# Output projection through w_out moved to split float32r products, with its weight slots, rounding steps and expert prefetch order rearranged

A Trainium2 kernel in raw Bass, reviewed for correctness before it was run.

## The reference

~~~python
import math
import jax, jax.numpy as jnp
from jax import lax
import numpy as np
D_MODEL = 1024
BATCH = 1
SEQ = 256
DEPTH = 1
N_BRANCH = 4
BRANCH_W = D_MODEL // 4
HEAD_DIM = 64
POOL_WINDOWS = (2, 4, 8, 16)
POOL_GROUP = BRANCH_W // len(POOL_WINDOWS)
FOX_HEADS = BRANCH_W // HEAD_DIM
DSA_HEADS = BRANCH_W // HEAD_DIM
IDX_HEADS = 4
IDX_DIM = 64
DSA_TOPK = 256
CONV_W = 31
CONV_CH = BRANCH_W
N_GROUPS = 4
EXPERTS_PER_GROUP = 4
N_EXPERTS = N_GROUPS * EXPERTS_PER_GROUP
TOP_K_INNER = 2
D_FF_EXPERT = D_MODEL // 2
Q_BLOCK = 128
LN_EPS = 1e-5
NEG_INF = -1e30
DEEPNORM_ALPHA = (2.0 * DEPTH) ** 0.25
DEEPNORM_BETA = (8.0 * DEPTH) ** -0.25
SPLIT_SIZES = (
    BRANCH_W,
    FOX_HEADS * HEAD_DIM,
    FOX_HEADS * HEAD_DIM,
    FOX_HEADS * HEAD_DIM,
    FOX_HEADS,
    DSA_HEADS * HEAD_DIM,
    HEAD_DIM,
    HEAD_DIM,
    IDX_HEADS * IDX_DIM,
    IDX_DIM,
    IDX_HEADS,
    2 * CONV_CH,
    N_BRANCH * D_MODEL,
)
P_TOTAL = sum(SPLIT_SIZES)
kernel_name = "hybrid_pool_fox_dsa_conv_hmoe_deepnorm"
def layer_norm(x, g, b):
    xf = x.astype(jnp.float32)
    mu = jnp.mean(xf, axis=-1, keepdims=True)
    var = jnp.mean(jnp.square(xf - mu), axis=-1, keepdims=True)
    return ((xf - mu) * lax.rsqrt(var + LN_EPS) * g + b).astype(x.dtype)
def split_columns(p):
    outs, off = [], 0
    for n in SPLIT_SIZES:
        outs.append(p[..., off:off + n])
        off += n
    return outs
def pool_mixer(v, pool_w, pool_scale):
    B, S, C = v.shape
    vf = v.astype(jnp.float32)
    cs = jnp.cumsum(vf, axis=1)
    pos = jnp.arange(1, S + 1, dtype=jnp.float32)
    outs = []
    for g, w in enumerate(POOL_WINDOWS):
        sl = slice(g * POOL_GROUP, (g + 1) * POOL_GROUP)
        csg = cs[..., sl]
        lag = jnp.pad(csg, ((0, 0), (w, 0), (0, 0)))[:, :S]
        cnt = jnp.minimum(pos, float(w))[None, :, None]
        outs.append((csg - lag) / cnt - vf[..., sl])
    pooled = jnp.stack(outs, axis=2).astype(v.dtype)
    mixed = jnp.einsum('bsgc,gcd->bsgd', pooled, pool_w).reshape(B, S, C)
    return mixed * pool_scale
def fox_attention(q, k, v, f_logit):
    B, S, H, Dh = q.shape
    nb = S // Q_BLOCK
    scale = HEAD_DIM ** -0.5
    c = jnp.cumsum(jax.nn.log_sigmoid(f_logit.astype(jnp.float32)), axis=1)
    c_k = c.transpose(0, 2, 1)
    qb = q.reshape(B, nb, Q_BLOCK, H, Dh).swapaxes(0, 1)
    cb = c.reshape(B, nb, Q_BLOCK, H).swapaxes(0, 1)
    kpos = jnp.arange(S)
    def block(args):
        qi, ci, start = args
        qpos = start + jnp.arange(Q_BLOCK)
        s = jnp.einsum('bqhd,bkhd->bhqk', qi, k).astype(jnp.float32) * scale
        s = s + ci.transpose(0, 2, 1)[..., None] - c_k[:, :, None, :]
        s = jnp.where(kpos[None, :] <= qpos[:, None], s, NEG_INF)
        p = jax.nn.softmax(s, axis=-1).astype(v.dtype)
        return jnp.einsum('bhqk,bkhd->bqhd', p, v)
    out = lax.map(block, (qb, cb, jnp.arange(nb) * Q_BLOCK))
    return out.swapaxes(0, 1).reshape(B, S, H * Dh)
def dsa_attention(q, k, v, q_idx, k_idx, w_idx):
    B, S, H, Dh = q.shape
    nb = S // Q_BLOCK
    topk = min(DSA_TOPK, S // 4)
    scale = HEAD_DIM ** -0.5
    slopes = jnp.asarray([2.0 ** (-8.0 * (h + 1) / DSA_HEADS) for h in range(DSA_HEADS)],
                         dtype=jnp.float32)
    qb = q.reshape(B, nb, Q_BLOCK, H, Dh).swapaxes(0, 1)
    qib = q_idx.reshape(B, nb, Q_BLOCK, IDX_HEADS, IDX_DIM).swapaxes(0, 1)
    wib = w_idx.reshape(B, nb, Q_BLOCK, IDX_HEADS).swapaxes(0, 1)
    kpos = jnp.arange(S)
    gather = jax.vmap(lambda a, i: a[i])
    def block(args):
        qi, qii, wi, start = args
        qpos = start + jnp.arange(Q_BLOCK)
        rel = jax.nn.relu(jnp.einsum('bqhd,bkd->bqhk', qii, k_idx).astype(jnp.float32))
        score = jnp.einsum('bqhk,bqh->bqk', rel, wi.astype(jnp.float32))
        score = jnp.where(kpos[None, None, :] <= qpos[None, :, None], score, NEG_INF)
        _, idx = lax.top_k(score, topk)
        k_sel = gather(k, idx)
        v_sel = gather(v, idx)
        logits = jnp.einsum('bqhd,bqkd->bhqk', qi, k_sel).astype(jnp.float32) * scale
        dist = (qpos[None, :, None] - idx).astype(jnp.float32)
        logits = logits - slopes[None, :, None, None] * dist[:, None]
        valid = (idx <= qpos[None, :, None])[:, None]
        logits = jnp.where(valid, logits, NEG_INF)
        p = jax.nn.softmax(logits, axis=-1).astype(v.dtype)
        return jnp.einsum('bhqk,bqkd->bqhd', p, v_sel)
    out = lax.map(block, (qb, qib, wib, jnp.arange(nb) * Q_BLOCK))
    return out.swapaxes(0, 1).reshape(B, S, H * Dh)
def conv_module(a, conv_dw, conv_b, ln_g, ln_b):
    C = CONV_CH
    h = a[..., :C] * jax.nn.sigmoid(a[..., C:])
    y = lax.conv_general_dilated(h, conv_dw[:, None, :].astype(h.dtype), window_strides=(1,),
                                 padding=((CONV_W - 1, 0),),
                                 dimension_numbers=('NWC', 'WIO', 'NWC'),
                                 feature_group_count=C) + conv_b
    return jax.nn.silu(layer_norm(y, ln_g, ln_b))
def hier_moe(x, rg, rg_b, re, re_b, wg, wu, wd):
    B, S, D = x.shape
    t = x.reshape(-1, D)
    pg = jax.nn.softmax((t @ rg).astype(jnp.float32) + rg_b, axis=-1)
    pg_top, g_idx = lax.top_k(pg, 1)
    le = ((t @ re).astype(jnp.float32) + re_b).reshape(-1, N_GROUPS, EXPERTS_PER_GROUP)
    le = jnp.take_along_axis(le, g_idx[:, :, None], axis=1)[:, 0]
    pe_top, e_idx = lax.top_k(jax.nn.softmax(le, axis=-1), TOP_K_INNER)
    pe_top = pe_top / jnp.sum(pe_top, axis=-1, keepdims=True)
    gate = pg_top * pe_top
    expert_id = g_idx * EXPERTS_PER_GROUP + e_idx
    combine = jnp.sum(jax.nn.one_hot(expert_id, N_EXPERTS, dtype=jnp.float32) * gate[..., None],
                      axis=1)
    out = jnp.zeros(t.shape, jnp.float32)
    for e in range(N_EXPERTS):
        h = jax.nn.silu(t @ wg[e]) * (t @ wu[e])
        out = out + combine[:, e:e + 1] * (h @ wd[e]).astype(jnp.float32)
    return out.astype(x.dtype).reshape(B, S, D)
def setup_inputs(seed: int = 0) -> dict:
    key = jax.random.key(seed)
    ks = jax.random.split(key, 32)
    L, D = DEPTH, D_MODEL
    f32 = jnp.float32
    nrm = lambda k, shape, s: (jax.random.normal(k, shape, f32) * s)
    return {
        "x": nrm(ks[0], (BATCH, SEQ, D), 1.0),
        "ln_in_g": 1.0 + nrm(ks[1], (D,), 0.05),
        "ln_in_b": nrm(ks[2], (D,), 0.05),
        "w_in": nrm(ks[3], (L, D, P_TOTAL), D ** -0.5),
        "b_forget": 3.0 + nrm(ks[4], (L, FOX_HEADS), 0.5),
        "b_gate": nrm(ks[5], (L, N_BRANCH * D), 0.1),
        "pool_w": nrm(ks[6], (L, len(POOL_WINDOWS), POOL_GROUP, POOL_GROUP), POOL_GROUP ** -0.5),
        "pool_scale": 1.0 + nrm(ks[7], (L, BRANCH_W), 0.1),
        "conv_dw": nrm(ks[8], (L, CONV_W, CONV_CH), CONV_W ** -0.5),
        "conv_b": nrm(ks[9], (L, CONV_CH), 0.02),
        "conv_ln_g": 1.0 + nrm(ks[10], (L, CONV_CH), 0.05),
        "conv_ln_b": nrm(ks[11], (L, CONV_CH), 0.05),
        "w_branch": nrm(ks[12], (L, N_BRANCH, BRANCH_W, D), BRANCH_W ** -0.5),
        "w_out": nrm(ks[13], (L, D, D), D ** -0.5 * DEEPNORM_BETA),
        "ln1_g": 1.0 + nrm(ks[14], (L, D), 0.05),
        "ln1_b": nrm(ks[15], (L, D), 0.05),
        "router_g": nrm(ks[16], (L, D, N_GROUPS), D ** -0.5),
        "router_g_b": nrm(ks[17], (L, N_GROUPS), 0.01),
        "router_e": nrm(ks[18], (L, D, N_EXPERTS), D ** -0.5),
        "router_e_b": nrm(ks[19], (L, N_EXPERTS), 0.01),
        "expert_w_gate": nrm(ks[20], (L, N_EXPERTS, D, D_FF_EXPERT), D ** -0.5),
        "expert_w_up": nrm(ks[21], (L, N_EXPERTS, D, D_FF_EXPERT), D ** -0.5),
        "expert_w_down": nrm(ks[22], (L, N_EXPERTS, D_FF_EXPERT, D), D_FF_EXPERT ** -0.5 * DEEPNORM_BETA),
        "ln2_g": 1.0 + nrm(ks[23], (L, D), 0.05),
        "ln2_b": nrm(ks[24], (L, D), 0.05),
    }
def reference(x, ln_in_g, ln_in_b, w_in, b_forget, b_gate, pool_w, pool_scale, conv_dw, conv_b,
              conv_ln_g, conv_ln_b, w_branch, w_out, ln1_g, ln1_b, router_g, router_g_b,
              router_e, router_e_b, expert_w_gate, expert_w_up, expert_w_down, ln2_g, ln2_b):
    B, S, D = x.shape
    h = layer_norm(x, ln_in_g, ln_in_b)
    for l in range(DEPTH):
        (pool_v, fq, fk, fv, ff, dq, dk, dv, iq, ik, iw, conv_in, gate) = split_columns(h @ w_in[l])
        br_a = pool_mixer(pool_v, pool_w[l], pool_scale[l])
        br_b = fox_attention(fq.reshape(B, S, FOX_HEADS, HEAD_DIM),
                             fk.reshape(B, S, FOX_HEADS, HEAD_DIM),
                             fv.reshape(B, S, FOX_HEADS, HEAD_DIM),
                             ff + b_forget[l])
        br_c = dsa_attention(dq.reshape(B, S, DSA_HEADS, HEAD_DIM), dk, dv,
                             iq.reshape(B, S, IDX_HEADS, IDX_DIM), ik, iw)
        br_d = conv_module(conv_in, conv_dw[l], conv_b[l], conv_ln_g[l], conv_ln_b[l])
        branches = jnp.stack([br_a, br_b.astype(br_a.dtype), br_c.astype(br_a.dtype),
                              br_d.astype(br_a.dtype)], axis=2)
        up = jnp.einsum('bsnc,ncd->bsnd', branches, w_branch[l])
        g = jax.nn.sigmoid(gate.reshape(B, S, N_BRANCH, D) + b_gate[l].reshape(N_BRANCH, D))
        mixed = jnp.sum(g * up, axis=2) @ w_out[l]
        h = layer_norm(DEEPNORM_ALPHA * h + mixed, ln1_g[l], ln1_b[l])
        moe = hier_moe(h, router_g[l], router_g_b[l], router_e[l], router_e_b[l],
                       expert_w_gate[l], expert_w_up[l], expert_w_down[l])
        h = layer_norm(DEEPNORM_ALPHA * h + moe, ln2_g[l], ln2_b[l])
    return h
_drawn_inputs = setup_inputs
def setup_inputs(seed=0):
    import zlib
    import numpy as np
    out = dict(_drawn_inputs(seed))
    spreads = {}
    factors = {'b_forget': 37.096,
     'b_gate': 3.403,
     'conv_b': 5.38,
     'conv_ln_g': 3.383,
     'conv_ln_b': 5.323,
     'router_g_b': 24.32,
     'router_e_b': 24.201}
    for name, (base, spread) in spreads.items():
        noise = np.random.default_rng([zlib.crc32(name.encode()), seed]).standard_normal(out[name].shape)
        drawn = base * np.exp(spread * noise) if base else spread * noise
        out[name] = __import__('jax').numpy.asarray(drawn.astype(out[name].dtype))
    for name, factor in factors.items():
        out[name] = (out[name] * factor).astype(out[name].dtype)
    return out
~~~

## The kernel before

This version passed the check below.

Parts that the change does not touch are left out, as marked.

~~~python
import concourse.bass as bass
from concourse import mybir
from contextlib import ExitStack
def hybrid_trunk_kernel(nc: bass.Bass, a: dict, out: bass.AP):
    F32 = mybir.dt.float32
    I32 = mybir.dt.int32
    ALU = mybir.AluOpType
    ACT = mybir.ActivationFunctionType
    AX = mybir.AxisListType
    P = 128
    T, D = a["x"].shape[1], a["x"].shape[2]
    TB = T // P
    KC = D // P
    HALF = 512
    BW = D // 4
    DH = 64
    NH = BW // DH
    CONV_W = a["conv_dw"].shape[1]
    PADC = CONV_W - 1
    PADP = 16
    NB = 4
    NG = a["router_g"].shape[2]
    NE = a["router_e"].shape[2]
    EPG = NE // NG
    DFF = a["expert_w_gate"].shape[3]
    FC = DFF // P
    PAIRS = NE // 2
    BODY = 4
    CAP = 64
    PASSES = T // CAP
    TOPK = min(256, T // 4)
    ROUNDS = TOPK // 8
    NEG = -1e30
    TAKEN = -3e38
    EPS = 1e-5
    ALPHA = 2.0 ** 0.25
    SCALE = float(DH) ** -0.5
    SLOPES = [2.0 ** (-8.0 * (h + 1) / NH) for h in range(NH)]
    WINDOWS = (2, 4, 8, 16)
    sizes = dict(pool=BW, fq=BW, fk=BW, fv=BW, ff=NH, dq=BW, dk=DH, dv=DH, iq=BW, ik=DH, iw=NH,
                 conv=2 * BW, gate=NB * D)
    col, at = {}, 0
    for name, n in sizes.items():
# ... lines 44 to 47 left out
    w_br = a["w_branch"][0].rearrange("n (k p) d -> p (n k) d", p=P)
    w_out = a["w_out"][0].rearrange("(k p) d -> p k d", p=P)
    e_gate = a["expert_w_gate"][0].rearrange("e (k p) f -> p e k f", p=P)
    e_up = a["expert_w_up"][0].rearrange("e (k p) f -> p e k f", p=P)
# ... lines 52 to 66 left out
    NROW = at
    NIN = 2 * KC
    ctx = ExitStack()
    with ctx:
        def sb(name, shape, dt=F32):
            return ctx.enter_context(nc.sbuf_tensor(name, shape, dt))
        def sem(name):
            return ctx.enter_context(nc.semaphore(name))
        SLOTS = 6
        RING = 8
        with ExitStack() as rooms:
            rounded = [rooms.enter_context(nc.sbuf_tensor(f"rounded{i}", [P, KC * HALF], mybir.dt.float32r))
                       for i in range(SLOTS)]
        ring = sb("ring", [P, RING, KC * HALF])
        gates = sb("gates", [P, 2, KC * HALF])
        gflat = gates[:, :, :].rearrange("p a n -> p (a n)")
        xflat = ring[:, SLOTS:RING, :].rearrange("p a n -> p (a n)")
        place = {0: 0, 1: KC * HALF, 2: 0, 3: 0}
        def early(part, shape, rows=P):
            n = 1
            for d in shape:
                n *= d
            at = place[part]
            place[part] += n
            assert place[part] <= (1 if part == 0 else 2) * KC * HALF
# ... lines 92 to 96 left out
            return v
        hT = sb("hT", [P, KC, T])
        hn = sb("hn", [P, TB, D])
        work = sb("work", [P, TB, D])
# ... lines 101 to 129 left out
        convy = early(3, [2, T])
        brT = early(3, [NB, 2, T])
        fs = sb("fs", [P, 6, TB, NH])
        lsb = early(0, [TB, NH, P])
# ... lines 134 to 163 left out
        acc = hn
        bank = ctx.enter_context(nc.psum_tensor("bank", [P, 8, HALF], F32))
        def pair_bank(i):
            return bank[:, i:i + 2, :].rearrange("p a (j k) -> p (a j) k", j=2)
        s_x = [sem(f"x_loaded{t}") for t in range(TB)]
        s_vin = sem("ln_in_rows_loaded")
        s_vr = sem("other_vector_rows_loaded")
        s_bf = sem("forget_bias_loaded")
        s_small = sem("small_params_loaded")
        s_slot = [sem(f"slot{i}_loaded") for i in range(RING)]
        s_lnp = sem("ln_params_loaded")
        s_bg = [sem(f"bgate{i}_loaded") for i in range(2)]
        s_wout = [sem(f"w_out{i}_loaded") for i in range(2)]
        s_const = sem("constants_built")
        s_ppad = sem("pool_rows_padded")
        s_idf = sem("identity_built")
        s_vT = sem("vector_rows_turned")
        s_vcol = sem("vector_columns_ready")
        s_var = sem("row_variance_ready")
        s_std = sem("row_std_ready")
        s_z = sem("x_normalised")
        s_xT = sem("x_turned")
        s_hTa = sem("hT_by_scalar")
        s_hTd = sem("hT_by_vector")
        s_hn = sem("hn_ready")
        UNITS = ["iq", "ik", "misc", "dq", "dk", "fq", "fk", "fv", "pool", "convb", "conva"]
        s_unit = sem("unit_projected")
        s_uout = {u: sem(f"{u}_out_of_psum") for u in UNITS}
        s_gate = sem("gate_projected")
        s_hThi = sem("hT_rounded")
        s_hTlo = sem("hT_rest_rounded")
# ... lines 195 to 225 left out
        s_up = sem("branch_projected")
        s_mix = sem("branch_merged")
        s_mT = sem("merged_turned")
        s_mTo = sem("merged_turned_out")
        s_o = sem("output_projected")
        s_y1 = sem("residual_added")
        s_z1 = sem("layer1_normalised")
# ... lines 233 to 267 left out
        m_acc = sem("residual_sum_begun_or_added_to")
        s_dch = sem("vector_chain")
        s_pch = sem("gpsimd_chain")
        s_ach = sem("scalar_chain")
        s_shift = sem("last_mean_over_std_ready")
        s_zlast = sem("last_half_block_normalised")
        s_fin = sem("output_rows_ready")
        s_fin2 = sem("last_half_block_ready")
        s_out = sem("output_stored")
        block = ctx.enter_context(nc.Block())
        FRONT = {"s_idx": (0, 1), "s_dsa": (1, 3), "s_fox": (2, 1), "s_val": (3, 2), "s_conv": (4, 1),
                 "g0": (5, 1), "g1": (2, 1), "g2": (4, 1), "g3": (5, 1), "g4": (2, 1), "g5": (4, 1),
                 "g6": (5, 1), "g7": (2, 1), "wb0": (4, 1), "wb1": (5, 1)}
        SLOT = {name: s for name, (s, _) in FRONT.items()}
        FIRST = [0] * RING
        LOADED, BEFORE, last_in = {}, {}, {}
        for name, (s, transfers) in FRONT.items():
            FIRST[s] += 16 * transfers
            LOADED[name] = FIRST[s]
            BEFORE[name] = last_in.get(s)
            last_in[s] = name
        def slot(name, cols=HALF):
            return ring[:, SLOT[name], 0:KC * cols].rearrange("p (k n) -> p k n", n=cols)
        def loaded(eng, name):
            eng.wait_ge(s_slot[SLOT[name]], LOADED[name])
        def rounded_slot(s):
            return rounded[s][:, :].rearrange("p (k n) -> p k n", n=HALF)
        hT_part = [rounded[0][:, i * KC * T:(i + 1) * KC * T].rearrange("p (k t) -> p k t", t=T)
                   for i in range(2)]
        QUARTER = KC * HALF // 4
        def tile_part(t, i):
            return 1 + 2 * (t % 2) if i == 0 else SLOT[f"g{t}"]
        IDXC, DSAC = BW + DH, BW + 2 * DH + 2 * NH
        USED = {"s_idx": (s_unit, 2), "s_dsa": (s_unit, 5), "s_fox": (s_unit, 7), "s_val": (s_unit, 9),
                "s_conv": (s_unit, 11)}
        USED.update({f"g{t}": (s_gate, 2 * t + 2) for t in range(8)})
        USED.update({f"wb{q}": (s_up, 8 * q + 8) for q in range(2)})
        def slot_free(eng, name):
            if BEFORE[name]:
                eng.wait_ge(*USED[BEFORE[name]])
        def expert_slot(s):
            return ring[:, s, :].rearrange("p (e k n) -> p e k n", e=2, n=HALF)
        def expert_part(pair, part):
            e, h = slice(2 * pair, 2 * pair + 2), part % 2
            if part < 4:
                return (e_gate, e_up)[part // 2][:, e, h * FC:(h + 1) * FC, :]
            return e_down[:, e, :, h * HALF:(h + 1) * HALF]
        PART_USED = (m_g0, m_g, m_u0, m_u, m_y0, m_y)
        def load_part(eng, s, pair, part):
            src = expert_part(pair, part)
            for e in range(2):
                eng.dma_start(expert_slot(s)[:, e], src[:, e]).then_inc(s_slot[s], 8 * 2)
        @block.sync
        def _(sp):
            for t in range(TB):
                sp.dma_start(work[:, t, :], x_v[:, t, :]).then_inc(s_x[t], 16)
            sp.dma_start(slot("s_idx", IDXC), w_in[:, :, col["iq"]:col["iq"] + IDXC])\
                .then_inc(s_slot[0], 16)
            d = slot("s_dsa", DSAC)
            n = BW + 2 * DH
            sp.dma_start(d[:, :, 0:n], w_in[:, :, col["dq"]:col["dq"] + n]).then_inc(s_slot[1], 16)
            sp.dma_start(d[:, :, n:n + NH], w_in[:, :, col["iw"]:col["iw"] + NH]).then_inc(s_slot[1], 16)
            sp.dma_start(d[:, :, n + NH:n + 2 * NH], w_in[:, :, col["ff"]:col["ff"] + NH])\
                .then_inc(s_slot[1], 16)
            sp.dma_start(slot("s_fox"), w_in[:, :, col["fq"]:col["fq"] + 2 * BW]).then_inc(s_slot[2], 16)
            v = slot("s_val")
            sp.dma_start(v[:, :, 0:BW], w_in[:, :, col["pool"]:col["pool"] + BW]).then_inc(s_slot[3], 16)
            sp.dma_start(v[:, :, BW:2 * BW], w_in[:, :, col["fv"]:col["fv"] + BW]).then_inc(s_slot[3], 16)
            sp.dma_start(slot("s_conv"), w_in[:, :, col["conv"]:col["conv"] + 2 * BW])\
                .then_inc(s_slot[4], 16)
            def load_bgate(t):
                dq, n = divmod(t, NB)
                if t >= 2:
                    sp.wait_ge(s_gbias, t - 1)
# ... lines 342 to 344 left out
            for t in range(8):
                dq, n = divmod(t, NB)
                slot_free(sp, f"g{t}")
                c = col["gate"] + n * D + dq * HALF
                sp.dma_start(slot(f"g{t}"), w_in[:, :, c:c + HALF]).then_inc(s_slot[SLOT[f"g{t}"]], 16)
                if t:
                    load_bgate(t - 1)
            load_bgate(7)
            for dq in range(2):
                slot_free(sp, f"wb{dq}")
                sp.dma_start(slot(f"wb{dq}"), w_br[:, :, dq * HALF:(dq + 1) * HALF])\
                    .then_inc(s_slot[SLOT[f"wb{dq}"]], 16)
            def load_w_out(j):
                sp.wait_ge(s_mix, 2 * NB * (j + 1))
                sp.dma_start(gates[:, j, :].rearrange("p (k n) -> p k n", n=HALF),
                             w_out[:, :, j * HALF:(j + 1) * HALF]).then_inc(s_wout[j], 16)
            sp.wait_ge(s_gate, 14)
            load_part(sp, 1, 0, 1)
            sp.wait_ge(s_gate, 16)
            load_part(sp, 0, 0, 0)
            load_part(sp, 3, 0, 3)
            load_w_out(0)
            load_part(sp, 2, 0, 2)
            sp.wait_ge(*USED["wb0"])
            load_part(sp, 4, 0, 4)
            load_w_out(1)
            sp.wait_ge(*USED["wb1"])
            load_part(sp, 5, 0, 5)
            for e in range(RING - SLOTS):
                load_part(sp, SLOTS + e, 1, e)
            def load_pairs(body, half, first):
                for n in range(first, BODY * 6):
                    pair, part = divmod(n, 6)
                    before, bpart = divmod(n - RING + BODY * 6, 6)
                    sp.wait_ge(PART_USED[bpart], body * BODY + before - BODY + 1)
                    load_part(sp, n % RING, half * BODY + pair, part)
            load_pairs(0, 0, RING)
            load_pairs(1, 1, 0)
            sp.wait_ge(s_np, 1)
            npass = sp.value_load(npass_i[0:1, 0:1], min_val=1, max_val=PASSES)
            with sp.If(npass > 1):
                with sp.Fori(1, npass) as again:
                    for half in range(2):
# ... lines 388 to 396 left out
        def _(pool):
# ... lines 398 to 416 left out
            for g, w in enumerate(WINDOWS):
                r = slice(DH * (g % 2), DH * (g % 2) + DH)
                link(pool.tensor_scalar(rcnt[r, g // 2, :], disti[r, :], float(w), None, ALU.min))
            link(pool.iota(disti[:, 0:CAP], [[1, CAP]], base=0, channel_multiplier=0))
# ... lines 421 to 439 left out
            pool.wait_ge(s_xT, TB)
            pool.wait_ge(s_hn, TB)
            pool.memset(poolv[:, :, 0:PADP], 0.0)
            pool.memset(pooled[0][:, :, 0:PADP], 0.0)
            pool.memset(pooled[1][:, :, 0:PADP], 0.0).then_inc(s_ppad, 1)
            for t in range(8):
                dq, nb = divmod(t, NB)
                pool.wait_ge(s_bg[t % 2], 16 * (t // 2 + 1))
                pool.wait_ge(s_gout, 2 * (t + 1))
                g = gates[:, dq, :].rearrange("p (t n c) -> p t n c", t=TB, n=NB)[:, :, nb, :]
                pool.tensor_tensor(g, g, bgate[:, t % 2, :].unsqueeze(1).broadcast_to([P, TB, HALF]),
                                   ALU.add).then_inc(s_gbias, 1)
            pool.wait_ge(s_lnp, 64)
            for t in range(TB):
                pool.wait_ge(s_zT, t + 1)
                affine(t, work, s_h1)
            pool.wait_ge(s_lnp, 96)
            pool.wait_ge(s_zlast, 1)
            o = work[:, 1, HALF:D]
            link(pool.tensor_tensor(o, o, lnp[:, 0, HALF:D], ALU.mult))
            pool.tensor_tensor(o, o, lnp[:, 1, HALF:D], ALU.add).then_inc(s_fin2, 1)
        @block.scalar
        def _(act):
            nln = [0]
            def root(t):
# ... lines 465 to 467 left out
            def turned_rows(t, turned, bk, gain, bias, done, k0=0):
                act.wait_ge(turned, t + 1)
                for k in range(k0, k0 + KC // 2):
                    c = k - k0
                    last = act.activation(hT[:, k, t * P:(t + 1) * P],
                                          bank[:, bk + 2 * t + k0 // (KC // 2), c * P:(c + 1) * P],
                                          ACT.Identity, bias=vcol[:, ROW[bias] + k:ROW[bias] + k + 1],
# ... lines 475 to 496 left out
            u = unit("iq")
            act.activation(iqT[:, :, :], u, ACT.Copy).then_inc(s_uout["iq"], 1)
            for name, dst in (("ik", ikT),):
                u = unit(name)
                act.activation(dst[0:DH, :], u[0:DH, 0, :], ACT.Copy)
                act.activation(dst[DH:P, :], u[0:DH, 0, :], ACT.Copy).then_inc(s_uout[name], 1)
            u = unit("misc")
            act.activation(misc[:, :, :], u[:, :, 0:DH + 2 * NH], ACT.Copy).then_inc(s_uout["misc"], 1)
            relu(0)
            act.wait_ge(s_ls, 1)
            act.activation(fs[:, 2], fs[:, 1], ACT.Exp, scale=-1.0).then_inc(s_lsa, 1)
            u = unit("dq")
            act.activation(dqT[:, :, :], u, ACT.Copy, scale=SCALE).then_inc(s_uout["dq"], 1)
            act.wait_ge(s_ls, 2)
            act.activation(fs[:, 4], fs[:, 3], ACT.Ln).then_inc(s_lsa, 1)
            relu(1)
            u = unit("dk")
            act.activation(dkT[0:DH, :], u[0:DH, 0, :], ACT.Copy)
            act.activation(dkT[DH:P, :], u[0:DH, 0, :], ACT.Copy).then_inc(s_uout["dk"], 1)
            act.wait_ge(s_unit, 2)
            act.wait_ge(s_hTd, TB)
            act.activation(hT_part[0], hT[:, :, :], ACT.Copy).then_inc(s_hThi, 1)
            def tile_rounded(t):
                if t < 2:
                    act.wait_ge(s_unit, (5, 9)[t])
                else:
                    act.wait_ge(s_gate, 2 * (t - 1))
                loaded(act, f"g{t}")
                for q in range(4):
                    c = slice(q * QUARTER, (q + 1) * QUARTER)
                    act.activation(rounded[tile_part(t, 0)][:, c], ring[:, SLOT[f"g{t}"], c], ACT.Copy)\
                        .then_inc(s_hi, 1)
            u = unit("fq")
            act.activation(fqT[:, :, :], u, ACT.Copy, scale=SCALE).then_inc(s_uout["fq"], 1)
            tile_rounded(0)
            u = unit("fk")
            act.activation(fkT[:, :, :], u, ACT.Copy).then_inc(s_uout["fk"], 1)
            u = unit("fv")
            act.activation(fv[:, :, :], u, ACT.Copy).then_inc(s_uout["fv"], 1)
            def exps(i):
                b = i % TB
# ... lines 538 to 545 left out
            def turned(kc):
# ... lines 547 to 550 left out
                if need:
                    act.wait_ge(s_pv, need)
                act.activation(probT[:, kc, :], bank[:, 6, :], ACT.Copy).then_inc(s_pTo, 1)
            def branch(i):
                act.wait_ge(s_pv, 2 * (i + 1))
                act.activation(brT[:, 1 + i], bank[:, 7, :].rearrange("p (j t) -> p j t", j=2),
                               ACT.Copy).then_inc(s_att, 1)
            def gate_out(t, b):
                act.wait_ge(s_gate, 2 * t + b + 1)
                dq, nb = divmod(t, NB)
                g = gates[:, dq, :].rearrange("p (t n c) -> p t n c", t=TB, n=NB)
                act.activation(g[:, b, nb, :], bank[:, b, :], ACT.Copy).then_inc(s_gout, 1)
            exps(0)
            act.wait_ge(s_ppad, 1)
            u = unit("pool")
            act.activation(poolv[:, :, PADP:PADP + T], u, ACT.Copy).then_inc(s_uout["pool"], 1)
            tile_rounded(1)
            exps(1)
# ... lines 569 to 598 left out
            for q in range(2):
                r = slice(DH * q, DH * q + DH)
                for j in range(2):
                    c = ROW["pool_scale"] + j
                    last = act.activation(brT[r, 0, j, :], bank[r, 2 + q, j * T:(j + 1) * T],
                                          ACT.Copy, scale=vcol[r, c:c + 1])
            last.then_inc(s_poolo, 1)
            tile_rounded(7)
# ... lines 607 to 610 left out
            def sig(t):
                dq, nb = divmod(t, NB)
                act.wait_ge(s_gbias, t + 1)
                g = gates[:, dq, :].rearrange("p (t n c) -> p t n c", t=TB, n=NB)[:, :, nb, :]
                act.activation(g, g, ACT.Sigmoid).then_inc(s_gsig, 1)
            for t in range(3):
# ... lines 617 to 620 left out
            gate_out(7, 1)
            for t in range(6, 8):
                sig(t)
            act.wait_ge(s_czT, 1)
            for c in range(2):
                last = act.activation(brT[:, 3, c, :], bank[:, 7, c * T:(c + 1) * T], ACT.Silu,
                                      bias=vcol[:, ROW["conv_ln_b"] + c:ROW["conv_ln_b"] + c + 1],
                                      scale=vcol[:, ROW["conv_ln_g"] + c:ROW["conv_ln_g"] + c + 1])
            last.then_inc(s_cbr, 1)
            act.wait_ge(s_hn, TB)
            act.dma_start(lnp[:, 0, :], a["ln1_g"][0].partition_broadcast(P)).then_inc(s_lnp, 16)
            act.dma_start(lnp[:, 1, :], a["ln1_b"][0].partition_broadcast(P)).then_inc(s_lnp, 16)
            for i in range(4):
                act.wait_ge(s_mT, i + 1)
                act.activation(hT[:, 2 * i:2 * i + 2, :],
                               bank[:, 4 + i % 2, :].rearrange("p (c t) -> p c t", c=2), ACT.Copy)\
                    .then_inc(s_mTo, 1)
            root(0)
            turned_rows(0, s_zT, 4, "ln1_g", "ln1_b", s_h1Ta)
            root(1)
            turned_rows(0, s_zT, 4, "ln1_g", "ln1_b", s_h1Ta, KC // 2)
            turned_rows(1, s_zT, 4, "ln1_g", "ln1_b", s_h1Ta)
            act.wait_ge(s_re, 1)
            act.activation(rt[:, 8, :, 0:2 * NG + 1], rt[:, 7, :, 0:2 * NG + 1], ACT.Exp).then_inc(s_rex, 1)
            act.wait_ge(s_h1, TB)
            act.dma_start(lnp[:, 0, :], a["ln2_g"][0].partition_broadcast(P)).then_inc(s_lnp, 16)
            act.dma_start(lnp[:, 1, :], a["ln2_b"][0].partition_broadcast(P)).then_inc(s_lnp, 16)
            act.wait_ge(s_np, 1)
            npass = act.value_load(npass_i[0:1, 0:1], min_val=1, max_val=PASSES)
            act.wait_ge(m_xg0, 1)
            act.activation(xg[:, 0:KC // 2, :].rearrange("p k s -> p (k s)"), bank[:, 2, :], ACT.Copy)\
                .then_inc(m_xga, 1)
            with act.Fori(0, act.snap(npass * PAIRS)) as it:
                act.wait_ge(m_g, it + 1)
                act.activation(silu_g[:, :], bank[:, 0, :], ACT.Silu).then_inc(m_silu, 1)
                act.wait_ge(m_xg0, it + 2)
                act.activation(xg[:, 0:KC // 2, :].rearrange("p k s -> p (k s)"), bank[:, 2, :], ACT.Copy)\
                    .then_inc(m_xga, 1)
                act.wait_ge(m_y, it + 1)
                act.activation(yexp[:, HALF:D], bank[:, 6, :], ACT.Copy).then_inc(m_ya, 1)
            root(0)
            root(1)
# ... lines 663 to 666 left out
        def _(pe):
# ... lines 668 to 686 left out
            def by_channel(w, c0, width):
                o = start_unit()
                m = min(P, width)
                for c in range((width + P - 1) // P):
                    for k in range(KC):
                        last = pe.matmul(o[0:m, c, :], w[:, k, c0 + c * P:c0 + c * P + m], hT[:, k, :],
                                         start=(k == 0), stop=(k == KC - 1))
                last.then_inc(s_unit, 1)
            def by_token(w, c0, width):
                o = start_unit()
                for t in range(TB):
                    for k in range(KC):
                        last = pe.matmul(o[:, t, 0:width], hT[:, k, t * P:(t + 1) * P],
                                         w[:, k, c0:c0 + width], start=(k == 0), stop=(k == KC - 1))
                last.then_inc(s_unit, 1)
            def scores(qT, kT, shared, b, done):
                n = (b + 1) * P
                o = pair_bank(4)
                for j in range(2):
                    for par in range(2):
                        r = slice(DH * par, DH * par + DH)
                        k = kT[r, 0:n] if shared else kT[r, j, 0:n]
                        last = pe.matmul(o[:, 2 * par + j, 0:n], qT[r, j, b * P:(b + 1) * P], k,
# ... lines 710 to 712 left out
            pe.wait_ge(s_hTd, TB)
            loaded(pe, "s_idx")
            w = slot("s_idx", IDXC)
            by_channel(w, 0, BW)
            by_channel(w, BW, DH)
            loaded(pe, "s_dsa")
            w = slot("s_dsa", DSAC)
            by_token(w, BW + DH, DH + 2 * NH)
            pe.wait_ge(s_uout["iq"], 1)
# ... lines 722 to 726 left out
            by_channel(w, BW, DH)
            loaded(pe, "s_fox")
            w = slot("s_fox")
            by_channel(w, 0, BW)
# ... lines 731 to 758 left out
            def gate(t, b):
# ... lines 760 to 764 left out
                for k in range(KC):
                    if b == 0 and k % 2 == 0:
                        pe.wait_ge(s_lo, 4 * t + k // 2 + 1)
                    for hpart, wpart in ((0, 0), (0, 1), (1, 0)):
                        last = pe.matmul(bank[:, b, :], hT_part[hpart][:, k, b * P:(b + 1) * P],
                                         w[wpart][:, k, :], start=(k == 0 and hpart == wpart),
                                         stop=(k == KC - 1 and hpart == 1))
                last.then_inc(s_gate, 1)
            nturn = [0]
            def turn(i, kc):
# ... lines 775 to 833 left out
            for g in range(4):
                r = slice(DH * (g % 2), DH * (g % 2) + DH)
                last = pe.matmul(bank[r, 2 + g % 2, (g // 2) * T:(g // 2 + 1) * T], poolw[r, g // 2, :],
                                 pooled[0][r, g // 2, PADP:PADP + T], start=True, stop=True)
# ... lines 838 to 851 left out
            for c in range(2):
                for t in range(TB):
                    last = pe.transpose(bank[:, 7, c * T + t * P:c * T + (t + 1) * P],
                                        glu[:, t, c * P:(c + 1) * P], ident[:, :])
            last.then_inc(s_czT, 1)
            pe.wait_ge(s_att, 2)
            pe.wait_ge(s_poolo, 1)
            def turn_merged(i):
                pe.wait_ge(s_mix, 8 * (i // 2 + 1))
                if i < 2:
                    pe.wait_ge(s_lg, 4)
                else:
                    pe.wait_ge(s_mTo, i - 1)
                for kk in range(2):
                    for t in range(TB):
                        k = 2 * i + kk
                        last = pe.transpose(bank[:, 4 + i % 2, kk * T + t * P:kk * T + (t + 1) * P],
                                            work[:, t, k * P:(k + 1) * P], ident[:, :])
                last.then_inc(s_mT, 1)
            def out_part(j, t, k0, k1):
                if k0 == 0:
                    pe.wait_ge(s_mix, 13 + 2 * t + j)
                w = gates[:, j, :].rearrange("p (k n) -> p k n", n=HALF)
                for k in range(k0, k1):
                    if k % 2 == 0:
                        pe.wait_ge(s_mTo, k // 2 + 1)
                    last = pe.matmul(bank[:, 2 * t + j, :], hT[:, k, t * P:(t + 1) * P], w[:, k, :],
                                     start=(k == 0), stop=(k == KC - 1))
                if k1 == KC:
                    last.then_inc(s_o, 1)
            i = 0
            for dq in range(2):
                loaded(pe, f"wb{dq}")
                w = slot(f"wb{dq}")
                for t in range(TB):
                    for n in range(NB):
                        if i < 2:
                            pe.wait_ge(s_gout, 16)
                        if n == 3:
                            pe.wait_ge(s_cbr, 1)
                        if i >= 4:
                            pe.wait_ge(s_mix, i - 3)
                        for kc in range(2):
                            last = pe.matmul(bank[:, i % 4, :], brT[:, n, kc, t * P:(t + 1) * P],
                                             w[:, 2 * n + kc, :], start=(kc == 0), stop=(kc == 1))
                        last.then_inc(s_up, 1)
                        i += 1
                    if dq == 1 and t == 0:
                        turn_merged(0)
                        turn_merged(1)
            pe.wait_ge(s_wout[0], 16)
            out_part(0, 0, 0, KC // 2)
            turn_merged(2)
            out_part(0, 1, 0, KC // 2)
            turn_merged(3)
            for t in range(TB):
                out_part(0, t, KC // 2, KC)
            pe.wait_ge(s_wout[1], 16)
            for t in range(TB):
                out_part(1, t, 0, KC)
            turn_rows(s_z1, 4, s_zT)
            for t in range(TB):
                pe.wait_ge(s_h1Ta, t + 2)
                if t:
                    pe.wait_ge(s_h1Td, 1)
                for k in range(KC):
                    last = pe.matmul(bank[0:NG + NE, t, 0:P], rw[:, k, :], hT[:, k, t * P:(t + 1) * P],
                                     start=(k == 0), stop=(k == KC - 1))
                last.then_inc(s_rtT, 1)
            for t in range(TB):
# ... lines 922 to 951 left out
            with pe.Fori(0, pe.snap(npass * (PAIRS // BODY))) as body:
                for j in range(BODY):
                    it = body * BODY + j
                    def weights(part):
                        load = 6 * j + part
                        s = load % RING
                        each = BODY * 6 // RING
                        pe.wait_ge(s_slot[s], body * (32 * each) + FIRST[s] + 32 * (load // RING + 1))
                        return expert_slot(s)
                    pe.wait_ge(m_xga, it + 1)
                    for part in range(4):
# ... lines 963 to 966 left out
                        for k in range(FC):
                            for e in range(2):
                                last = pe.matmul(bank[CAP * e:CAP * e + CAP, part // 2, :],
                                                 xg[:, FC * h + k, CAP * e:CAP * e + CAP], w[:, e, k, :],
                                                 start=(h == 0 and k == 0), stop=(h == 1 and k == FC - 1))
                        last.then_inc(PART_USED[part], 1)
                    pe.wait_ge(m_dispw, it + 1)
# ... lines 974 to 1008 left out
        def _(dve):
# ... lines 1010 to 1085 left out
            def tile_rest(t):
                for q in range(4):
                    c = slice(q * QUARTER, (q + 1) * QUARTER)
                    dve.wait_ge(s_hi, 4 * t + q + 1)
                    dve.tensor_tensor(rounded[SLOT[f"g{t}"]][:, c], ring[:, SLOT[f"g{t}"], c],
                                      rounded[tile_part(t, 0)][:, c], ALU.subtract).then_inc(s_lo, 1)
            dve.wait_ge(s_const, 1)
            index_score(0)
            dve.wait_ge(s_lsa, 2)
            dve.scalar_tensor_tensor(out=fs[:, 5], in0=fs[:, 0], scalar=0.0, in1=fs[:, 4],
                                     op0=ALU.min, op1=ALU.subtract).then_inc(s_lsb, 1)
            dve.wait_ge(s_lsb, 1)
            dve.tensor_copy(lsb[:, :, :, :], fs[:, 5].unsqueeze(3).broadcast_to([P, TB, NH, P]))\
# ... lines 1099 to 1151 left out
            def tap(taps):
                for j in taps:
                    for c in range(2):
# ... lines 1155 to 1159 left out
                        else:
                            dve.wait_ge(s_dch, done[c])
                            ins = dve.scalar_tensor_tensor(out=convy[:, c, :], in0=src, scalar=w,
                                                           in1=convy[:, c, :], op0=ALU.mult, op1=ALU.add)
                        if j == CONV_W - 1 and c == 1:
                            ins.then_inc(s_conv, 1)
                        else:
                            done[c] = chain(ins)
            dve.wait_ge(s_hThi, 1)
            dve.tensor_tensor(hT_part[1], hT[:, :, :], hT_part[0], ALU.subtract).then_inc(s_hTlo, 1)
            tile_rest(0)
            fox(0)
# ... lines 1172 to 1197 left out
            for g, w in enumerate(WINDOWS):
                dst = pooled[g % 2]
                j0 = g // 2
                link(dve.tensor_tensor(dst[:, j0:2, PADP:], src[:, j0:2, PADP:],
                                       src[:, j0:2, PADP - w // 2:PADP + T - w // 2], ALU.add))
                r = slice(DH * (g % 2), DH * (g % 2) + DH)
                link(dve.tensor_tensor(pmean[r, g // 2, :], dst[r, g // 2, PADP:], rcnt[r, g // 2, :], ALU.mult))
                src = dst
            dve.tensor_tensor(pooled[0][:, :, PADP:], pmean[:, :, :], poolv[:, :, PADP:], ALU.subtract)\
                .then_inc(s_poolin, 1)
            tile_rest(6)
            tile_rest(7)
            dve.wait_ge(s_cT, 1)
            for t in range(TB):
                row_stats(t, bank[:, 6, t * T:(t + 1) * T], BW)
            for t in range(TB):
                inverse_std(t)
            for t in range(TB):
                last = normalise(t, bank[:, 6, t * T:(t + 1) * T], glu[:, t, :])
            last.then_inc(s_cz, 1)
            i = 0
            for dq in range(2):
                g = gates[:, dq, :].rearrange("p (t n c) -> p t n c", t=TB, n=NB)
                for t in range(TB):
                    o = work[:, t, dq * HALF:(dq + 1) * HALF]
                    if i == 0:
                        dve.wait_ge(s_hn, TB)
                    for nb in range(NB):
                        dve.wait_ge(s_up, i + 1)
                        dve.wait_ge(s_gsig, 4 * dq + nb + 1)
                        dst = o if nb == 0 else tmp[:, nb % 2, :]
                        ins = dve.tensor_tensor(dst, bank[:, i % 4, :], g[:, t, nb, :], ALU.mult)
                        if nb:
                            link(ins)
                            dve.tensor_tensor(o, o, tmp[:, nb % 2, :], ALU.add).then_inc(s_mix, 1)
                        else:
                            ins.then_inc(s_mix, 1)
                        i += 1
                        dve.wait_ge(s_mix, i)
            dve.wait_ge(s_mT, 4)
            def residual(t, j):
                dve.wait_ge(s_o, 2 * j + t + 1)
                c = slice(j * HALF, (j + 1) * HALF)
                link(dve.scalar_tensor_tensor(out=work[:, t, c], in0=hn[:, t, c], scalar=ALPHA,
                                              in1=bank[:, 2 * t + j, :], op0=ALU.mult, op1=ALU.add))
            for t in range(TB):
                residual(t, 0)
                half_stats(t, work[:, t, 0:HALF], 0)
            for t in range(TB):
                residual(t, 1)
                half_stats(t, work[:, t, HALF:D], 1)
                row_var(t, 2)
# ... lines 1250 to 1256 left out
            R = [rt[:, i] for i in range(16)]
# ... lines 1258 to 1260 left out
            NR = NG + 1
# ... lines 1262 to 1284 left out
            link(dve.tensor_tensor(R[7][:, :, 0:NG], lg[:, :, 0:NG],
                                   top[:, 0, :, 0:1].broadcast_to([P, TB, NG]), ALU.subtract))
            dve.tensor_tensor(R[7][:, :, NG:NG + NR], top[:, 1], top[:, 0], ALU.subtract).then_inc(s_re, 1)
            dve.wait_ge(s_rank, 1)
            ranks = bank[:, 1, 0:2 * NE].rearrange("p (t e) -> p t e", t=TB)
# ... lines 1290 to 1388 left out
_INS = ["x", "ln_in_g", "ln_in_b", "w_in", "b_forget", "b_gate", "pool_w", "pool_scale", "conv_dw", "conv_b",
        "conv_ln_g", "conv_ln_b", "w_branch", "w_out", "ln1_g", "ln1_b", "router_g", "router_g_b",
        "router_e", "router_e_b", "expert_w_gate", "expert_w_up", "expert_w_down", "ln2_g", "ln2_b"]
def kernel(**inputs):
# ... lines 1393 to 1398 left out
    for name in _INS:
        v = _np.ascontiguousarray(inputs[name])
        arrays[f"in_{name}_dram"] = v
        aps[name] = nc.dram_tensor(f"in_{name}_dram", v.shape, _mybir.dt.from_np(v.dtype),
                                   kind="ExternalInput").ap()
    shape = arrays["in_x_dram"].shape
    out = nc.dram_tensor("out_0_dram", shape, _mybir.dt.float32, kind="ExternalOutput").ap()
# ... lines 1406 to 1409 left out
~~~

## The change

The output projection ran as plain fp32 matmuls. It now runs as three float32r products per K-chunk (high by high, high by rest, rest by high), as the gate projection already does, to cut TensorE time while keeping close to fp32 accuracy. The two halves of `w_out` are loaded early into ring slots 2 and 3 instead of waiting for the gate buffer. ScalarE rounds them, GpSimd forms the rests, and VectorE forms the rest of the turned merged rows. Prefetch of the first expert weights is reordered around the slots that stay busy longer.

~~~diff
--- before.py
+++ after.py
@@ -75,9 +75,9 @@
         SLOTS = 6
         RING = 8
         with ExitStack() as rooms:
             rounded = [rooms.enter_context(nc.sbuf_tensor(f"rounded{i}", [P, KC * HALF], mybir.dt.float32r))
-                       for i in range(SLOTS)]
+                       for i in range(RING + 1)]
         ring = sb("ring", [P, RING, KC * HALF])
         gates = sb("gates", [P, 2, KC * HALF])
         gflat = gates[:, :, :].rearrange("p a n -> p (a n)")
         xflat = ring[:, SLOTS:RING, :].rearrange("p a n -> p (a n)")
@@ -172,9 +172,11 @@
         s_small = sem("small_params_loaded")
         s_slot = [sem(f"slot{i}_loaded") for i in range(RING)]
         s_lnp = sem("ln_params_loaded")
         s_bg = [sem(f"bgate{i}_loaded") for i in range(2)]
-        s_wout = [sem(f"w_out{i}_loaded") for i in range(2)]
+        s_wohi = sem("w_out_quarter_rounded")
+        s_wolo = sem("w_out_quarter_rest_rounded")
+        s_mTlo = sem("merged_turned_rest_rounded")
         s_const = sem("constants_built")
         s_ppad = sem("pool_rows_padded")
         s_idf = sem("identity_built")
         s_vT = sem("vector_rows_turned")
@@ -276,9 +278,9 @@
         s_out = sem("output_stored")
         block = ctx.enter_context(nc.Block())
         FRONT = {"s_idx": (0, 1), "s_dsa": (1, 3), "s_fox": (2, 1), "s_val": (3, 2), "s_conv": (4, 1),
                  "g0": (5, 1), "g1": (2, 1), "g2": (4, 1), "g3": (5, 1), "g4": (2, 1), "g5": (4, 1),
-                 "g6": (5, 1), "g7": (2, 1), "wb0": (4, 1), "wb1": (5, 1)}
+                 "g6": (5, 1), "g7": (2, 1), "wb0": (4, 1), "wb1": (5, 1), "wo0": (2, 1), "wo1": (3, 1)}
         SLOT = {name: s for name, (s, _) in FRONT.items()}
         FIRST = [0] * RING
         LOADED, BEFORE, last_in = {}, {}, {}
         for name, (s, transfers) in FRONT.items():
@@ -293,8 +295,9 @@
         def rounded_slot(s):
             return rounded[s][:, :].rearrange("p (k n) -> p k n", n=HALF)
         hT_part = [rounded[0][:, i * KC * T:(i + 1) * KC * T].rearrange("p (k t) -> p k t", t=T)
                    for i in range(2)]
+        WO_PART = [(1, SLOT["wo0"]), (RING, SLOT["wo1"])]
         QUARTER = KC * HALF // 4
         def tile_part(t, i):
             return 1 + 2 * (t % 2) if i == 0 else SLOT[f"g{t}"]
         IDXC, DSAC = BW + DH, BW + 2 * DH + 2 * NH
@@ -353,26 +356,24 @@
             for dq in range(2):
                 slot_free(sp, f"wb{dq}")
                 sp.dma_start(slot(f"wb{dq}"), w_br[:, :, dq * HALF:(dq + 1) * HALF])\
                     .then_inc(s_slot[SLOT[f"wb{dq}"]], 16)
-            def load_w_out(j):
-                sp.wait_ge(s_mix, 2 * NB * (j + 1))
-                sp.dma_start(gates[:, j, :].rearrange("p (k n) -> p k n", n=HALF),
-                             w_out[:, :, j * HALF:(j + 1) * HALF]).then_inc(s_wout[j], 16)
-            sp.wait_ge(s_gate, 14)
-            load_part(sp, 1, 0, 1)
             sp.wait_ge(s_gate, 16)
-            load_part(sp, 0, 0, 0)
-            load_part(sp, 3, 0, 3)
-            load_w_out(0)
-            load_part(sp, 2, 0, 2)
-            sp.wait_ge(*USED["wb0"])
-            load_part(sp, 4, 0, 4)
-            load_w_out(1)
-            sp.wait_ge(*USED["wb1"])
-            load_part(sp, 5, 0, 5)
+            for j in range(2):
+                sp.dma_start(slot(f"wo{j}"), w_out[:, :, j * HALF:(j + 1) * HALF])\
+                    .then_inc(s_slot[SLOT[f"wo{j}"]], 16)
+            for name in ("wb0", "wb1"):
+                sp.wait_ge(*USED[name])
+                load_part(sp, SLOT[name], 0, SLOT[name])
+            sp.wait_ge(s_mix, 4 * NB)
             for e in range(RING - SLOTS):
                 load_part(sp, SLOTS + e, 1, e)
+            sp.wait_ge(s_o, 2)
+            for e in (1, 2):
+                load_part(sp, e, 0, e)
+            sp.wait_ge(s_o, 4)
+            for e in (0, 3):
+                load_part(sp, e, 0, e)
             def load_pairs(body, half, first):
                 for n in range(first, BODY * 6):
                     pair, part = divmod(n, 6)
                     before, bpart = divmod(n - RING + BODY * 6, 6)
@@ -448,8 +449,14 @@
                 pool.wait_ge(s_gout, 2 * (t + 1))
                 g = gates[:, dq, :].rearrange("p (t n c) -> p t n c", t=TB, n=NB)[:, :, nb, :]
                 pool.tensor_tensor(g, g, bgate[:, t % 2, :].unsqueeze(1).broadcast_to([P, TB, HALF]),
                                    ALU.add).then_inc(s_gbias, 1)
+            for j in range(2):
+                for q in range(4):
+                    c = slice(q * QUARTER, (q + 1) * QUARTER)
+                    pool.wait_ge(s_wohi, 4 * j + q + 1)
+                    pool.tensor_tensor(rounded[SLOT[f"wo{j}"]][:, c], ring[:, SLOT[f"wo{j}"], c],
+                                       rounded[WO_PART[j][0]][:, c], ALU.subtract).then_inc(s_wolo, 1)
             pool.wait_ge(s_lnp, 64)
             for t in range(TB):
                 pool.wait_ge(s_zT, t + 1)
                 affine(t, work, s_h1)
@@ -629,13 +636,26 @@
             last.then_inc(s_cbr, 1)
             act.wait_ge(s_hn, TB)
             act.dma_start(lnp[:, 0, :], a["ln1_g"][0].partition_broadcast(P)).then_inc(s_lnp, 16)
             act.dma_start(lnp[:, 1, :], a["ln1_b"][0].partition_broadcast(P)).then_inc(s_lnp, 16)
-            for i in range(4):
+            def merged_rounded(i):
                 act.wait_ge(s_mT, i + 1)
-                act.activation(hT[:, 2 * i:2 * i + 2, :],
+                act.activation(hT_part[0][:, 2 * i:2 * i + 2, :],
                                bank[:, 4 + i % 2, :].rearrange("p (c t) -> p c t", c=2), ACT.Copy)\
                     .then_inc(s_mTo, 1)
+            def w_out_rounded(j):
+                loaded(act, f"wo{j}")
+                for q in range(4):
+                    c = slice(q * QUARTER, (q + 1) * QUARTER)
+                    act.activation(rounded[WO_PART[j][0]][:, c], ring[:, SLOT[f"wo{j}"], c], ACT.Copy)\
+                        .then_inc(s_wohi, 1)
+            w_out_rounded(0)
+            merged_rounded(0)
+            merged_rounded(1)
+            act.wait_ge(s_mix, 2 * NB)
+            w_out_rounded(1)
+            merged_rounded(2)
+            merged_rounded(3)
             root(0)
             turned_rows(0, s_zT, 4, "ln1_g", "ln1_b", s_h1Ta)
             root(1)
             turned_rows(0, s_zT, 4, "ln1_g", "ln1_b", s_h1Ta, KC // 2)
@@ -860,9 +880,9 @@
                 pe.wait_ge(s_mix, 8 * (i // 2 + 1))
                 if i < 2:
                     pe.wait_ge(s_lg, 4)
                 else:
-                    pe.wait_ge(s_mTo, i - 1)
+                    pe.wait_ge(s_mTlo, i - 1)
                 for kk in range(2):
                     for t in range(TB):
                         k = 2 * i + kk
                         last = pe.transpose(bank[:, 4 + i % 2, kk * T + t * P:kk * T + (t + 1) * P],
@@ -870,14 +890,17 @@
                 last.then_inc(s_mT, 1)
             def out_part(j, t, k0, k1):
                 if k0 == 0:
                     pe.wait_ge(s_mix, 13 + 2 * t + j)
-                w = gates[:, j, :].rearrange("p (k n) -> p k n", n=HALF)
+                w = [rounded_slot(i) for i in WO_PART[j]]
                 for k in range(k0, k1):
                     if k % 2 == 0:
-                        pe.wait_ge(s_mTo, k // 2 + 1)
-                    last = pe.matmul(bank[:, 2 * t + j, :], hT[:, k, t * P:(t + 1) * P], w[:, k, :],
-                                     start=(k == 0), stop=(k == KC - 1))
+                        pe.wait_ge(s_mTlo, k // 2 + 1)
+                        pe.wait_ge(s_wolo, 4 * j + k // 2 + 1)
+                    for mpart, wpart in ((0, 0), (0, 1), (1, 0)):
+                        last = pe.matmul(bank[:, 2 * t + j, :], hT_part[mpart][:, k, t * P:(t + 1) * P],
+                                         w[wpart][:, k, :], start=(k == 0 and mpart == wpart),
+                                         stop=(k == KC - 1 and mpart == 1))
                 if k1 == KC:
                     last.then_inc(s_o, 1)
             i = 0
             for dq in range(2):
@@ -898,16 +921,14 @@
                         i += 1
                     if dq == 1 and t == 0:
                         turn_merged(0)
                         turn_merged(1)
-            pe.wait_ge(s_wout[0], 16)
             out_part(0, 0, 0, KC // 2)
             turn_merged(2)
             out_part(0, 1, 0, KC // 2)
             turn_merged(3)
             for t in range(TB):
                 out_part(0, t, KC // 2, KC)
-            pe.wait_ge(s_wout[1], 16)
             for t in range(TB):
                 out_part(1, t, 0, KC)
             turn_rows(s_z1, 4, s_zT)
             for t in range(TB):
@@ -1214,8 +1235,13 @@
                 inverse_std(t)
             for t in range(TB):
                 last = normalise(t, bank[:, 6, t * T:(t + 1) * T], glu[:, t, :])
             last.then_inc(s_cz, 1)
+            def merged_rest(i):
+                dve.wait_ge(s_mTo, i + 1)
+                c = slice(2 * i, 2 * i + 2)
+                dve.tensor_tensor(hT_part[1][:, c, :], bank[:, 4 + i % 2, :].rearrange("p (c t) -> p c t", c=2),
+                                  hT_part[0][:, c, :], ALU.subtract).then_inc(s_mTlo, 1)
             i = 0
             for dq in range(2):
                 g = gates[:, dq, :].rearrange("p (t n c) -> p t n c", t=TB, n=NB)
                 for t in range(TB):
@@ -1233,9 +1259,12 @@
                         else:
                             ins.then_inc(s_mix, 1)
                         i += 1
                         dve.wait_ge(s_mix, i)
-            dve.wait_ge(s_mT, 4)
+                        if i in (3 * NB + 1, 3 * NB + 2):
+                            merged_rest(i - 3 * NB - 1)
+            merged_rest(2)
+            merged_rest(3)
             def residual(t, j):
                 dve.wait_ge(s_o, 2 * j + t + 1)
                 c = slice(j * HALF, (j + 1) * HALF)
                 link(dve.scalar_tensor_tensor(out=work[:, t, c], in0=hn[:, t, c], scalar=ALPHA,
~~~

## The check

The check is the build for the chip, then a run in the instruction-level simulator with its race detector on. The run must end, and the outputs must be finite and agree with the reference within bounds. The ways it can end:

A. it passes
B. a data race: two accesses to the same memory (SBUF, PSUM or DRAM) that nothing orders, a PSUM bank conflict among them
C. a semaphore race: a wait that different increments can meet, or an increment or clear that is not ordered with a wait and can change what the wait sees
D. deadlock or hang: instructions wait on each other for ever, whether the build finds the cycle, the simulator stops, or the run times out
E. NaN or inf turns up in an output or on the way
F. wrong values: finite, but they differ from the reference by more than the check allows
G. a read of memory that was never written or still holds another tile's data, or an access out of bounds
H. the build refuses the kernel: no space, an operand or instruction that the hardware rules do not allow, or a check of the builder such as low-precision accumulation
I. the chip stops the program with an error

## The review, before the run

**Aliasing.** The `rounded` tensors are allocated and released before `ring`, so `rounded[i]` lies on ring slot i. Slots are 16 KiB and `ring` is eight of them, followed by `gates`. `rounded[RING]` is therefore `gates[:, 0]`. Nine temporary rooms (144 KiB) fit inside the 160 KiB of ring plus gates. `WO_PART` gives half 0 slots 1 (high) and 2 (rest in place). It gives half 1 `gates[:, 0]` (high) and slot 3 (rest in place).

**Who held those places before.**
- Slots 2 and 3 held g7's rest and high parts, read by PE until `s_gate` 16. SP waits `sp.wait_ge(s_gate, 16)` before both loads.
- Slot 1 held g6's high part, read until `s_gate` 14. ScalarE has waited for 16 in `gate_out(7, 1)` before it writes there.
- `gates[:, 0]` is read by the merge for i = 0..7. `act.wait_ge(s_mix, 2 * NB)` is 8, which covers all of them.
- Slot 0 (`hT_part`) is free after `s_gate` 16. ScalarE has that wait, and VectorE inherits it through `s_mTo`.

**Refill by experts.** `s_o` reaches 2 when both j = 0 tiles are complete, so slots 1 and 2 are free. It reaches 4 when j = 1 is complete, so slots 0 and 3 are free. PE has by then waited on `s_wolo` and `s_mTlo`, so GpSimd, VectorE and ScalarE accesses are also covered. Slots 4 and 5 still wait for `s_up` 8 and 16. Slots 6 and 7 keep the `s_mix` 16 wait that `load_w_out(1)` used to supply.

**Slot counts.** s_slot[2]: 16 (s_fox), 32, 48, 64 (g7), 80 (wo0). s_slot[3]: 32 (s_val), 48 (wo1). `FIRST` grows from the same table, so the expert wait `FIRST[s] + 32 * (load // RING + 1)` shifts with it. No two loads that share a slot semaphore are in flight with a wait that could confuse them.

**New semaphores.** Each has one incrementing engine.
- `s_wohi`: 8 from ScalarE. GpSimd waits 1..8.
- `s_wolo`: 8 from GpSimd. PE waits `4 * j + k // 2 + 1`, at most 8. A quarter is 1024 columns, two K-chunks, so the index matches.
- `s_mTlo`: 4 from VectorE. PE waits at most 4.

**PSUM banks 4 and 5.** PE transposes, ScalarE copies after `s_mT`, and VectorE subtracts after `s_mTo`. PE rewrites after `s_mTlo` `i - 1`, which is 1 for bank 4 and 2 for bank 5. The skill's PSUM page makes even two concurrent reads of one bank a collision, and `s_mTo` separates these two. The later `turn_rows` follows the `s_mTlo` 4 wait. Banks 0..3 keep `13 + 2 * t + j`.

**Deadlock.** VectorE stops after i = 13 and 14 for `s_mTo` 1 and 2. PE issues `turn_merged(0)` and `(1)` after up-product 11, needing only `s_mix` 8. ScalarE's `w_out_rounded(0)` needs only the load behind `s_gate` 16. All 16 up-products are issued before `out_part`, so VectorE can finish. `w_out_rounded(1)` does not depend on the output matmuls. GpSimd's new loop follows its eight bias additions and precedes the layer-1 work.

**Work buffer.** The removed `dve.wait_ge(s_mT, 4)` guarded `work` against `residual`. `merged_rest(3)` waits `s_mTo` 4, which implies it.

**Matmul flags.** `start` is true only for k = 0 with parts (0, 0). `stop` is true only for the last (1, 0). Both operands are float32r, the moving one with 512 columns, as in `gate`.

**Numerics.** Only rest by rest is dropped, and the rest is itself carried in float32r. The error should stay near fp32 level, so a router flip is unlikely.

**hT.** The merged rows no longer pass through it. Its next writers, in the layer-1 turn, run after `s_zT`, well past all earlier reads.

**Least trust.** `pool.tensor_tensor(rounded[SLOT[f"wo{j}"]][:, c], ...)` makes GpSimd produce a float32r operand, while visible precedents use ScalarE and VectorE. The operands are all in SBUF and the in-place update is element by element, so a dtype rule is the likeliest to object, and no page given states one. A second, smaller doubt is an unseen later buffer laid over `gates[:, 0]`, now read until `s_o` 4 instead of 2.

A 87%, B 3%, C 1%, D 2%, E 1%, F 2%, G 1%, H 3%, I 0%

Forecast: A

## The result

The version passed the check.

## Why

No run with a part left out is shown, so the slips below are read from the code and not run.

**Shared bytes.** Nine float32r rooms are released before `ring` and `gates` are allocated. `rounded[0]` to `rounded[7]` then fall on the ring slots and `rounded[RING]` on `gates[:, 0]`, if the allocator hands the freed space out again in order. The earlier version already relied on this for six slots. Slots 2 and 3 are reloaded after `sp.wait_ge(s_gate, 16)`, when the last gate product has read g7's rest and high part. A wait for 14 would have let the DMA overwrite them under those reads.

**`gates[:, 0]`.** VectorE reads it in merges i = 0 to 7. ScalarE overwrites it in `w_out_rounded(1)`, after `act.wait_ge(s_mix, 2 * NB)`, which is 8. In this order the wait is also implied: `merged_rounded(0)` needs `s_mT` 1, and `turn_merged(0)` on PE waits for `s_mix` 8. Moving the second rounding ahead of `merged_rounded(0)` without its wait would have been a race with VectorE.

**Banks 4 and 5.** Each bank now has two readers. ScalarE reads after `s_mT`, VectorE after `dve.wait_ge(s_mTo, i + 1)`, and PE writes again after `pe.wait_ge(s_mTlo, i - 1)`. With the old `s_mTo` there, that wait would not have covered the subtraction itself. PE's write would still have been covered, by the `s_mTlo` 1 and 2 waits in the first `out_part` before it, and by the `s_mix` 16 wait in `turn_merged(2)` and `(3)`, which VectorE raises in a merge that it issues after both subtractions.

**VectorE stopping inside the merge.** In code order PE issues up-products 0 to 11, `turn_merged(0)` and `(1)`, up-products 12 to 15, then `out_part`. VectorE stops for `merged_rest` with `s_mix` at 13 and 14. Up-product 11 needs `s_mix` 8 and up-product 15 needs 12, so PE does not wait for the stopped engine before delivering the turned rows. `merged_rest(2)` stands after the loop because `turn_merged(2)` waits for `s_mix` 16. At i = 15 inside the loop it would have deadlocked: VectorE would wait for `s_mTo` 3 while PE waited for the sixteenth merge.

**GpSimd order.** The rest loop follows the eight bias additions. ScalarE reaches `w_out_rounded(0)` only after `sig(7)`, which needs `s_gbias` 8. With the rest loop first, GpSimd would have waited for `s_wohi` while ScalarE waited for `s_gbias`.

**Counts.** Slot 2 reaches 80 with wo0 and slot 3 reaches 48 with wo1. `FIRST` comes from the same table, so PE's expert waits move along. `s_wolo` ends at 8 and `s_mTlo` at 4, equal to PE's largest waits.

**Expert refill.** `s_o` 2 means both j = 0 tiles have read slots 1 and 2. `s_o` 4 frees slots 0 and 3, because `hT_part` in slot 0 serves both halves. Loading slot 0 at `s_o` 2 would have changed the merged rows under the j = 1 products.

**Removed wait.** `dve.wait_ge(s_mT, 4)` protected `work`. `merged_rest(3)` waits for `s_mTo` 4, which cannot come before `s_mT` 4.

**Values.** The three products drop only rest by rest, as the gate projection already did. The pass shows that the error is within bounds, not by how much. It also shows that the GpSimd subtraction into float32r is accepted, for which no rule is printed. Whatever later shares `gates[:, 0]` lies in omitted lines, and only the pass speaks for it.

## On a chip

The pass leaves open the speed and the size of float32r rounding on silicon, both for ScalarE's copies and for GpSimd's subtraction; nothing shown measures either. The Trainium skill's PSUM page says that even a ScalarE read and a VectorE read of one bank and quadrant at the same time collide on trn2. In the code the `s_mTo` wait keeps the two reads of each turned bank apart.

## The review in hindsight

The forecast was right. The step that decided it was mapping `rounded[i]` onto the ring slots and `gates[:, 0]`, then finding for each place the last old reader and the wait that stands before the new writer. The second was placing VectorE's stops at 13 and 14 against PE's order, with "All 16 up-products are issued before `out_part`, so VectorE can finish."

Two steps could have been tighter, though neither changes the answer. The review rests `gates[:, 0]` on the `s_mix` 8 wait alone, while the chain through `s_mT` already orders it in the present program. It also states that `rounded[i]` lies on slot i as a consequence of early release, which assumes that the allocator reuses the freed space in order. The earlier version's working gate projection supports that for six slots only.

Its chosen doubt, GpSimd producing a float32r operand, was reasonable with no printed rule or visible precedent, and the build accepted it.

## What to carry to other kernels

When a buffer gains a second reader, check that the writer's wait covers both readers; `s_mTlo` could replace `s_mTo` here because VectorE itself waits for `s_mTo` before it reads. On PSUM, keep the two readers apart as well. When a wait is added inside a producer's loop, write down the other engine's instruction order and check that nothing before the awaited step needs a later trip of that loop. When weights move to other slots, recount each slot's semaphore total and find the last reader of every alias before the next load.
